# A change to a kernel

A Trainium2 kernel in raw Bass. Each change is traced through the code before it is run; then its result is given, and at the end why.

## The inputs

From the reference program:

~~~python
D_MODEL = 1024
BATCH = 1
SEQ = 256
DEPTH = 2
N_MIXERS = 2
HEAD_DIM = 64
MEM_LEN = 256
MEM_HEADS = 4
MIX_HEADS = D_MODEL // HEAD_DIM - MEM_HEADS
SWA_Q_HEADS = MIX_HEADS
SWA_KV_HEADS = MIX_HEADS // 4
WINDOW = 128
BLOCK = 128
DIFF_HEADS = MIX_HEADS // 2
DIFF_V_DIM = 2 * HEAD_DIM
N_EXPERTS = 64
TOP_K = 8
N_GROUPS = 8
TOPK_GROUPS = 4
EXPERT_HIDDEN = D_MODEL // 4
SHARED_HIDDEN = D_MODEL // 4
ROUTED_SCALE = 2.5
MOE_BLOCK = 256
DN_ALPHA = (2.0 * DEPTH) ** 0.25
DN_BETA = (8.0 * DEPTH) ** -0.25
LN_EPS = 1e-5
NEG = -1e30
kernel_name = 'hybrid_swa_sink_diffattn_memxattn_moe_deepnorm'
_drawn_inputs = setup_inputs
def setup_inputs(seed: int = 0) -> dict:
    key = jax.random.key(seed)
    ks = jax.random.split(key, 24)
    D = D_MODEL
    n_a = (DEPTH + 1) // 2
    n_b = DEPTH // 2
    sd = D ** -0.5
    nrm = lambda k, shape, scale: jax.random.normal(k, shape, jnp.float32) * scale
    qa, kva = SWA_Q_HEADS * HEAD_DIM, SWA_KV_HEADS * HEAD_DIM
    qb, vb = DIFF_HEADS * 2 * HEAD_DIM, DIFF_HEADS * DIFF_V_DIM
    mq = MEM_HEADS * HEAD_DIM
    w_in_a = jnp.concatenate([nrm(ks[0], (n_a, D, qa + kva), sd),
                              nrm(ks[1], (n_a, D, kva), sd * DN_BETA),
                              nrm(ks[2], (n_a, D, mq), sd)], axis=-1)
    w_in_b = jnp.concatenate([nrm(ks[3], (n_b, D, 2 * qb), sd),
                              nrm(ks[4], (n_b, D, vb), sd * DN_BETA),
                              nrm(ks[5], (n_b, D, mq), sd)], axis=-1)
    w_mem_kv = jnp.concatenate([nrm(ks[6], (DEPTH, D, mq), sd),
                                nrm(ks[7], (DEPTH, D, mq), sd * DN_BETA)], axis=-1)
    return {
        'x': nrm(ks[8], (BATCH, SEQ, D), 1.0),
        'mem': nrm(ks[9], (BATCH, MEM_LEN, D), 1.0),
        'w_in_a': w_in_a,
        'sinks': nrm(ks[10], (n_a, SWA_Q_HEADS), 0.5),
        'w_in_b': w_in_b,
        'lambda_qk': nrm(ks[11], (n_b, 4, HEAD_DIM), 0.1),
        'subln_g': 1.0 + nrm(ks[12], (n_b, DIFF_V_DIM), 0.02),
        'w_mem_kv': w_mem_kv,
        'w_out': nrm(ks[13], (DEPTH, D, D), sd * DN_BETA),
        'ln_g': 1.0 + nrm(ks[14], (DEPTH, 2, D), 0.02),
        'ln_b': nrm(ks[15], (DEPTH, 2, D), 0.02),
        'w_router': nrm(ks[16], (DEPTH, D, N_EXPERTS), sd),
        'router_bias': nrm(ks[17], (DEPTH, N_EXPERTS), 0.01),
        'w_gate': nrm(ks[18], (DEPTH, N_EXPERTS, D, EXPERT_HIDDEN), sd),
        'w_up': nrm(ks[19], (DEPTH, N_EXPERTS, D, EXPERT_HIDDEN), sd),
        'w_down': nrm(ks[20], (DEPTH, N_EXPERTS, EXPERT_HIDDEN, D), EXPERT_HIDDEN ** -0.5 * DN_BETA),
        'w_shared_gate': nrm(ks[21], (DEPTH, D, SHARED_HIDDEN), sd),
        'w_shared_up': nrm(ks[22], (DEPTH, D, SHARED_HIDDEN), sd),
        'w_shared_down': nrm(ks[23], (DEPTH, SHARED_HIDDEN, D), SHARED_HIDDEN ** -0.5 * DN_BETA),
    }
def setup_inputs(seed=0):
    import zlib
    import numpy as np
    out = dict(_drawn_inputs(seed))
    spreads = {}
    factors = {'sinks': 2.99, 'subln_g': 3.894}
    for name, (base, spread) in spreads.items():
        noise = np.random.default_rng([zlib.crc32(name.encode()), seed]).standard_normal(out[name].shape)
        drawn = base * np.exp(spread * noise) if base else spread * noise
        out[name] = __import__('jax').numpy.asarray(drawn.astype(out[name].dtype))
    for name, factor in factors.items():
        out[name] = (out[name] * factor).astype(out[name].dtype)
    return out
~~~

## The kernel

This version passes the check below. Parts that the changes do not touch are left out, as marked.

~~~python
import math
from contextlib import ExitStack
import numpy as np
import concourse.bass as bass
from concourse import mybir
F32 = mybir.dt.float32
BF16 = mybir.dt.bfloat16
F32R = mybir.dt.float32r
I32 = mybir.dt.int32
ALU = mybir.AluOpType
ACT = mybir.ActivationFunctionType
AX_X = mybir.AxisListType.X
P = 128
D = 1024
# ... lines 15 to 17 left out
DEPTH = 2
# ... lines 19 to 22 left out
NE = 64
NGROUP = 8
PER_GROUP = NE // NGROUP
TOPK_GROUPS = 4
HID = D // 4
# ... lines 28 to 31 left out
WINDOW = 128
KV_COLS = 2 * KV_HEADS * HD
KT = D // P
TT = SEQ // P
FT = HID // P
SLOTS = 64
TILE_SLOTS = SLOTS // TT
NO_SLOT = 1.0e6
RING = 4
PAIRS = NE // 2
UNROLL = RING // 2
MATRIX = KT * HID
REGION = 6
# ... lines 45 to 50 stand in the diff
RES_OCTET = RES_PAIR // OCT_PAIRS
HEADS_EARLY, HEADS_LATE = slice(0, 10), slice(10, 12)
MASKED = -1.0e32
BIG = 1.0e30
NBUF = 4
BATCH = 4
# ... lines 57 to 66 left out
def build_trunk(nc, x_in, xT_in, memT_in, w_in_a, sinks, w_in_b, lambda_qk, subln_g, w_mem_kv, w_out, ln_g, ln_b,
# ... lines 68 to 111 left out
    with ExitStack() as ctx:
        def sb(name, shape, dt=F32):
            return ctx.enter_context(nc.sbuf_tensor(name, shape, dt))
        named = {}
        def sem(name):
            if name not in named:
                named[name] = ctx.enter_context(nc.semaphore(name))
            return named[name]
# ... lines 120 to 129 left out
        work_at = nc.sbuf_base
# ... lines 131 to 133 left out
        def over(name, shape, at, dt=F32):
            return nc.alloc_sbuf_tensor_at(name, shape, dt, offset=at)
# ... lines 136 to 142 left out
        heads = over("heads", [P, TT, 768], xhalf_at + 8192)
        xg = work[:, 0:4096].rearrange("p (k s) -> p k s", k=KT)
# ... lines 145 to 155 stand in the diff
        scratch = acc[:].rearrange("p t n -> p (t n)")
# ... lines 157 to 164 left out
        ident_bf = sb("ident_bf", [P, P], BF16)
        ones = sb("ones", [P, P], BF16)
# ... lines 167 to 173 stand in the diff
        slots_in_tile = slot_no[:].rearrange("p (t s) -> p t s", s=TILE_SLOTS)
        lower = sb("lower", [P, NGROUP, NGROUP])
# ... lines 176 to 179 left out
        lamv = sb("lamv", [P, 8])
# ... lines 181 to 191 left out
        hsT = route[:].rearrange("p (f i) t e -> p f (i t e)", f=FT)
        top2 = sb("top2", [P, TT, NGROUP, 8])
        gsc = sb("gsc", [P, TT, NGROUP])
# ... lines 195 to 208 stand in the diff
        cmax = sb("cmax", [P, 1])
# ... lines 210 to 212 left out
        banks = [ctx.enter_context(nc.psum_tensor(f"bank{i}", [P, 512], F32)) for i in range(8)]
        yb = banks[0:2]
        sums = banks[4:8]
        up_bank, gate_bank = banks[2], banks[3]
        gather_bank = (0, 1, 2, 0, 1, 2, 0, 2)
        first_gather_bank = (0, 2, 1, 3, 0, 1, 2, 0)
        yend_bank = (yb[1][:, 0:256], gate_bank[:, 0:256])
# ... lines 220 to 228 left out
        def item_loads(it):
            l, name = it
            at = place_of[it]
# ... lines 232 to 252 left out
        def matrices(first, n=1):
# ... lines 254 to 322 left out
        def by_column(row):
            return row.rearrange("p (m k) -> p k m", k=KT)
        def by_chunk(row):
# ... lines 326 to 332 stand in the diff
        WARM = 17
        @block.sync
        def _(sp):
# ... lines 336 to 339 left out
            def load_part(it, part):
                dst, src = item_loads(it)[part]
                sp.dma_start(dst, src).then_inc(sem(f"landed_{it[1]}_{part}"), 16)
# ... lines 343 to 397 left out
            def last_up(l, units):
                sp.wait_ge(sem(f"hidden_{l}"), units)
                dst = matrices(matrix_at(1, 0, 1), 2).rearrange("p (e k n) -> p e k n", e=2, k=KT)
                src = w_up[l, PAIRS - 1].rearrange("p e (k n) -> p e k n", k=KT)
                for half in range(2):
                    ks = slice(half * KT // 2, (half + 1) * KT // 2)
                    sp.dma_start(dst[:, :, ks, :], src[:, :, ks, :]).then_inc(sem(f"up_landed{UNROLL + half}_{l}"), 16)
# ... lines 405 to 412 stand in the diff
                sp.sem_inc(sem(f"up_landed0_{l}"), 16)
                expert(l, 1, 0, 1)
            def load_up_apart(l):
                sp.dma_start(up_apart, by_k(w_up[l, 0, :, 0, :])).then_inc(sem(f"up_apart_{l}"), 16)
# ... lines 417 to 419 left out
            rows = [[(biasrow[:], router_bias.rearrange("(o a) b -> o a b", o=1).broadcast_to([P, DEPTH, NE])),
# ... lines 421 to 425 left out
            def load_rows(l):
                for dst, src in rows[l]:
                    sp.dma_start(dst, src).then_inc(sem("rows"), 16)
            def load_norm(n, extra):
                sp.wait_ge(sem(f"hidden_{n // 2}"), extra * PAIRS + (RES_PAIR + 1))
                row_pair(n)
            def row_pair(n):
                for i, w in enumerate((ln_g, ln_b)):
                    sp.dma_start(lnrow[:, i, :], w[n // 2, n % 2:n % 2 + 1, :].broadcast_to([P, D])).then_inc(sem(f"lnrow{n}"), 16)
            extra = None
            for l in range(DEPTH):
                for it in pre[l]:
                    if it[1] in before_it[l]:
                        used(sp, (l, before_it[l][it[1]]))
                    elif l > 0:
                        of_pair = 0 if place_of[it] >= REGION else 1
                        sp.wait_ge(sem(f"down_done_{l - 1}"), extra * NE + (NE - RING + 2 * of_pair + 2))
# ... lines 443 to 452 left out
                    if it == (0, "out0"):
                        load_rows(0)
                        for i, w in enumerate((ln_g, ln_b)):
                            sp.dma_start(lnrow[:, i, :], w[0, 0:1, :].broadcast_to([P, D])).then_inc(sem("lnrow0"), 16)
                        load_x()
                        pair(0, 0, 0, 2)
                    if it == (1, "in2"):
# ... lines 460 to 466 stand in the diff
                        for e in range(2):
# ... lines 468 to 538 left out
                with sp.If(extra > 0):
                    with sp.Fori(0, extra) as r:
# ... lines 541 to 544 left out
                            sp.sem_inc(sem(f"down_rest{e}_{l}"), 16)
# ... lines 546 to 551 stand in the diff
                            reload_down(l, before + UNROLL * i, i - 1, 1)
# ... lines 553 to 566 left out
            def store(t, cols):
                sp.dma_start(out[0, t * P:(t + 1) * P, cols], x[:, t, cols]).then_inc(sem("out"), 16)
# ... lines 569 to 577 left out
        def _(pool):
            made = sem("const")
            steps = 0
            def step(ins):
                nonlocal steps
                steps += 1
                ins.then_inc(made, 1)
                pool.wait_ge(made, steps)
            step(pool.memset(ident[:], 0.0))
            step(pool.affine_select(out=ident[:], in_=ident[:], compare_op=ALU.not_equal, fill=1.0, base=0,
                                    pattern=[[-1, P]], channel_multiplier=1))
            step(pool.tensor_copy(ident_bf[:], ident[:]))
            step(pool.memset(ones[:], 1.0))
            step(pool.affine_select(out=before[:], in_=ones[:], compare_op=ALU.is_gt, fill=0.0, base=0,
                                    pattern=[[1, P]], channel_multiplier=-1))
# ... lines 593 to 596 left out
            step(pool.affine_select(out=negdist[:], in_=negdist[:], compare_op=ALU.is_ge, fill=MASKED, base=P,
                                    pattern=[[-1, 2 * P]], channel_multiplier=1))
            step(pool.affine_select(out=negdist[:], in_=negdist[:], compare_op=ALU.is_ge, fill=MASKED,
                                    base=WINDOW - 1 - P, pattern=[[1, 2 * P]], channel_multiplier=-1))
# ... lines 601 to 610 stand in the diff
            step(pool.memset(eps[:], LN_EPS))
            assert steps == CONSTS
            for l in range(DEPTH):
                base = 0 if l == 0 else len(jobs[0])
# ... lines 615 to 661 left out
        def _(pe):
# ... lines 663 to 667 left out
            pe.wait_ge(sem("const"), IDENT)
# ... lines 669 to 677 left out
            def product(dst, pairs):
                for n, (a, b) in enumerate(pairs):
                    last = pe.matmul(dst, a, b, start=(n == 0), stop=(n == len(pairs) - 1))
                return last
# ... lines 682 to 685 left out
            for l in range(DEPTH):
# ... lines 687 to 874 left out
                        pe.wait_ge(sem("turned"), pbase + first_product(l, j))
# ... lines 876 to 885 left out
                    pe.wait_ge(sem("turned"), m0 + len(pair))
# ... lines 887 to 985 left out
                pe.wait_ge(sem("rows"), ROWS[l] * 16)
# ... lines 987 to 998 left out
                pe.wait_ge(sem("const"), CONSTS)
# ... lines 1000 to 1005 left out
                product(bank_at(g)[:, rank_columns[1]], [(ones[:], both)]).then_inc(sem("group"), 1)
# ... lines 1007 to 1009 left out
                def s_(name):
# ... lines 1011 to 1017 stand in the diff
                        if earlier:
                            chunk_out(O, earlier[-1])
                        if backs is None and k == 0:
                            pe.wait_ge(sem(f"shared_silu_{l}"), TT)
                        if backs is None and k in (1, 2):
                            pe.wait_ge(sem(f"shared_h_{l}"), k)
# ... lines 1024 to 1030 stand in the diff
                        for t in range(TT):
                            if backs is None and k == 0 and t == 1:
                                pe.wait_ge(sem("xhi"), TT * (l + 1))
                                pe.wait_ge(sem("xlo"), XLO * l + 2)
# ... lines 1035 to 1051 stand in the diff
                    b, first = j % 2, place == 0
                    pe.wait_ge(s_(f"gate_landed{2 * b}"), rs * 16 + 16)
                    if place == 1:
# ... lines 1055 to 1070 left out
                def up(U, j, rs, kept, r, place, by_halves=False):
                    b = j % 2
                    pe.wait_ge(s_("hT_ready"), U + 1)
                    pe.wait_ge(s_(f"up_landed{2 * b}"), rs * 16 + 16)
                    if not by_halves:
                        pe.wait_ge(s_(f"up_landed{2 * b + 1}"), rs * 16 + 16)
                    for e in range(2):
                        if kept:
                            pe.wait_ge(s_(f"kept_1{e}"), 16)
                    w = [up_view(b, e) for e in range(2)]
# ... lines 1081 to 1087 stand in the diff
                            pe.wait_ge(s_(f"up_landed{2 * b + 1}"), rs * 16 + 16)
                        for e in range(2):
                            last = pe.matmul(up_bank[slots_of(e), 0:HID], xg[:, k, slots_of(2 * j + e)], w[e][:, k, :],
                                             start=(k == 0), stop=(k == KT - 1))
                    last.then_inc(s_("hidden"), 1)
                def turn_h(U):
                    pe.wait_ge(s_("h_ready"), U + 1)
# ... lines 1095 to 1106 stand in the diff
                            w.append(resident_view(2, e))
                        else:
                            w.append(down_view(b, e))
                    pe.wait_ge(s_("hT_ready"), U + 2)
                    for half in range(2):
                        if half == 0:
                            pe.wait_ge(s_("xg_act"), 4 * gathers + 1)
                        else:
                            pe.wait_ge(s_("xg_dve"), 4 * gathers + 1)
                            pe.wait_ge(s_("back_ready"), turned + 1)
                            pe.wait_ge(s_("gcol_ready"), turned + 1)
# ... lines 1118 to 1135 stand in the diff
                    for e in range(2):
                        pe.wait_ge(s_(f"down_landed{2 * b + e}"), r * (STEPS * 16) + STEPS * 16)
                        w.append(down_view(b, e))
                    pe.wait_ge(s_("hT_ready"), U + 2)
                    for part, (dst, cols) in enumerate([(yb[0][:], slice(0, 512)), (yend_bank[0], slice(512, 768)),
# ... lines 1141 to 1143 left out
                                pe.wait_ge(s_(f"down_rest{e}"), r * 16 + 16)
# ... lines 1145 to 1183 stand in the diff
                    for q in ((), (0,), (1, 2, 3))[shared or 0]:
# ... lines 1185 to 1198 stand in the diff
                    for j in range(OCT_PAIRS):
                        unit(r, RES_OCTET, j, kept=(j == 0), kept_before=(j == 1))
                    with pe.Fori(RES_OCTET + 1, OCTETS - 1) as o:
                        for j in range(OCT_PAIRS):
                            unit(r, o, j)
# ... lines 1204 to 1210 stand in the diff
                    scatter_end(1).then_inc(s_("rounded"), 1)
                for n in (2, 0, 3, 1):
# ... lines 1213 to 1218 stand in the diff
            src = bank_at(G[0, f"k{n}"])
# ... lines 1220 to 1227 left out
        def _(act):
# ... lines 1229 to 1232 left out
            def copy(dst, src):
                return act.activation(dst, src, ACT.Copy)
            def scaled(dst, src):
                return act.activation(dst, src, ACT.Copy, scale=SCALE)
            for it, part in (((0, "in1"), 0), ((0, "in1"), 1), ((0, "in0"), 0), ((0, "in0"), 1)):
                dst, src = item_loads(it)[part]
                act.dma_start(dst, src).then_inc(sem(f"landed_{it[1]}_{part}"), 16)
# ... lines 1240 to 1242 left out
            for l in range(DEPTH):
# ... lines 1244 to 1299 left out
                        .then_inc(sem("turned"), 1)
# ... lines 1301 to 1347 left out
                def logit_exp(t):
                    g = G[l, f"logit{t}"]
                    filled(act, g)
                    act.activation(rsc[:, t, :], bank_at(g)[:, 0:NE], ACT.Exp, scale=-1.0).then_inc(read, 1)
# ... lines 1352 to 1358 left out
                def shared_out(t, r):
                    act.wait_ge(sem(f"shared_turned_{l}"), r * TT + (t + 1))
                    copy(hsT[:, :, t * P:(t + 1) * P], shared_hT.rearrange("p (f s) -> p f s", f=FT)).then_inc(sem(f"shared_hT_{l}"), 1)
                def s_(name):
                    return sem(f"{name}_{l}")
                def silu(U):
                    act.wait_ge(s_("gated"), U + 1)
                    act.activation(sg, gate_bank[:, 0:HID], ACT.Silu).then_inc(s_("silu"), 1)
# ... lines 1367 to 1408 stand in the diff
                act.sem_inc(s_("shared_hT"), 1)
                act.wait_ge(s_("routed"), 1)
# ... lines 1411 to 1419 stand in the diff
                    for j in range(OCT_PAIRS):
                        unit(r, OCTETS - 1, j, last=(j == OCT_PAIRS - 1), shared=j)
                act.activation(lamv[:, 7:8], eps[:], ACT.Sqrt)
                act.wait_ge(sem("x_summed"), l + 1)
                act.activation(passed, x[:, 1, :], ACT.Copy, scale=-1.0 / D, accum_out=mv[:, 1, 0:1]).then_inc(sem("mean_less"), 1)
                norm_std(2 * l + 1, 0)
                act.wait_ge(sem("mean_less"), l + 1)
                act.activation(passed, x[:, 1, :], ACT.Square, bias=mv[:, 1, 0:1], accum_out=mv[:, 1, 1:2]).then_inc(sem("stats"), 1)
                act.wait_ge(sem("stats"), TT * (2 * l + 1) + 2)
                act.activation(std[:, 1, :], mv[:, 1, 1:2], ACT.Sqrt, scale=1.0 / D, bias=eps[:]).then_inc(sem("std"), 1)
        @block.vector
        def _(dve):
# ... lines 1432 to 1438 left out
            def copy(dst, src):
                return dve.tensor_copy(dst, src)
# ... lines 1441 to 1462 left out
            for l in range(DEPTH):
# ... lines 1464 to 1493 left out
                    dve.wait_ge(sem("const"), CONSTS)
                else:
                    dve.wait_ge(sem("const"), CONSTS + GATE_STEPS + 1)
# ... lines 1497 to 1499 left out
                    dve.wait_ge(sem("rows"), ROWS[1] * 16)
# ... lines 1501 to 1599 left out
                dve.wait_ge(sem("rows"), ROWS[l] * 16)
# ... lines 1601 to 1631 left out
                def s_(name):
                    return sem(f"{name}_{l}")
                def equal(dst, slots, e, n, r):
                    dve.wait_ge(s_("slots_set"), r + 1)
                    shape = [P, TT, n, slots.shape[-1]]
# ... lines 1637 to 1645 stand in the diff
# ... lines 1646 to 1670 left out
                def gathered(O, bank_of_chunk=gather_bank):
# ... lines 1672 to 1730 stand in the diff
                    last_octet = True
                    for j in range(OCT_PAIRS):
# ... lines 1733 to 1778 left out
~~~

## The check

Each version is built for the chip and then run in the instruction-level simulator with its race detector on. The run must end, and the outputs must be finite and agree with the reference within bounds. A version can fail by a data race, a semaphore race, a deadlock, NaN or inf, wrong values, a read of memory that it has not written, or a refusal by the build. The simulator fills memory that was never written with NaN and refuses most reads of bytes that still belong to an earlier tile.

## Change 1, to the kernel above

~~~diff
--- before.py
+++ after.py
@@ -45,6 +45,8 @@
 STEPS = PAIRS // UNROLL
 OCTET = 8
 OCT_PAIRS = OCTET // 2
+QUAD = 4
+QUADS = NE // QUAD
 OCTETS = NE // OCTET
 RES_PAIR = 16
 RES_STEP = RES_PAIR // UNROLL
@@ -145,11 +147,10 @@
         hidrow = work[:, 4096:4352]
         hT = [work[:, c:c + 256].rearrange("p (f s) -> p f s", f=FT) for c in (4352, 4864)]
         sg = work[:, 4608:4864]
-        yhalf = over("yhalf", [P, 2, D], work_at + 4 * 5120, F32R)
         yend = [work[:, 5120 + c:5120 + c + 256] for c in (512, 768)]
         hot8 = over("hot8", [P, TT, OCTET * TILE_SLOTS], work_at + 4 * 7168, F32R)
-        back = [over(f"back{i}", [P, P], work_at + 4 * (8192 + P * i), F32R) for i in range(OCT_PAIRS)]
-        hot_tile = [over(f"hot_tile{i}", [P, TT, 2 * TILE_SLOTS], work_at + 4 * (8704 + 64 * i), BF16) for i in range(2)]
+        back = [over(f"back{i}", [P, TT, P], work_at + 4 * (8192 + TT * P * i), F32R) for i in range(OCT_PAIRS // 2)]
+        hot_tile = [over(f"hot_tile{i}", [P, TT, QUAD * TILE_SLOTS], work_at + 4 * (8704 + P * i), BF16) for i in range(2)]
         sgs = work[:, 3584:4096].rearrange("p (t n) -> p t n", t=TT)
         hsrow = work[:, 7680:8192].rearrange("p (t n) -> p t n", t=TT)
         shared_wd = acc[:]
@@ -167,7 +168,9 @@
         zeros = sb("zeros", [P, 512], BF16)
         before = sb("before", [P, P], BF16)
         negdist = over("negdist", [P, 2 * P], xhalf_at + 3072)
+        apart_at = nc.sbuf_base
         apart = sb("apart", [P, FT, D])
+        yhalf = [over(f"yhalf{t}", [P, 2, D], at, F32R) for t, at in enumerate((work_at + 4 * 5120, apart_at))]
         up_apart = work[:, 5120:7168].rearrange("p (k n) -> p k n", k=KT)
         iota0 = sb("iota0", [P, TT * TILE_SLOTS])
         slot_no = sb("slot_no", [P, TT * TILE_SLOTS])
@@ -195,14 +198,15 @@
         cmp1 = sb("cmp1", [P, TT, NGROUP, NGROUP])
         cmp2 = sb("cmp2", [P, TT, NGROUP, NGROUP])
         grank = sb("grank", [P, TT, NGROUP])
-        gmask = sb("gmask", [P, TT, NGROUP])
+        gmask = gsc
         goff = sb("goff", [P, TT, NGROUP])
         top8 = sb("top8", [P, TT, 8])
         chosen = sb("chosen", [P, TT, NE], BF16)
         gparts = sb("gparts", [P, TT, NE, 3], BF16)
         gcol = sb("gcol", [P, OCT_PAIRS])
-        own_block = sb("own_block", [P, 2 * TT, 3])
-        slot_parts = sb("slot_parts", [P, 2 * TT, 3])
+        own_block = sb("own_block", [P, TT, QUAD, 3])
+        slot_parts = cmp1[:].rearrange("p t g h -> p t (g h)")[:, :, 0:QUAD * 3]
+        gend = lamv[:, 5:6]
         gsum = sb("gsum", [P, TT])
         grec = sb("grec", [P, TT])
         rank = sb("rank", [P, TT, NE])
@@ -326,7 +330,7 @@
             return row.rearrange("p (k m) -> p k m", k=KT)
         block = ctx.enter_context(nc.Block())
         IDENT = 2
-        CONSTS = 15
+        CONSTS = 19
         GATE_STEPS = 6
         XLO = 3
         ROWS = (2, 5)
@@ -405,8 +409,9 @@
             def reload(l, units, i, b, kept=False):
                 reload_gate(l, units, i, b, kept)
                 reload_up(l, units, i, b, kept)
-            def next_down(l):
-                sp.dma_start(apart[:], w_down[l, 1, :, 1, :].rearrange("p (f n) -> p f n", f=FT)).then_inc(sem("down_apart"), 16)
+            def load_down_apart(l):
+                sp.dma_start(apart[:], w_down[l, 1, :, 1, :].rearrange("p (f n) -> p f n", f=FT)).then_inc(sem(f"up_apart_{l}"), 16)
+            def next_down_rest(l):
                 sp.sem_inc(sem(f"down_landed{RING - 1}_{l}"), 16)
                 expert(l, 1, RING - 1, 2)
             def next_up(l):
@@ -460,7 +465,8 @@
                         used(sp, (1, "in3"))
                         next_up(1)
                     if it == (l, "out1"):
-                        next_down(l)
+                        load_down_apart(l)
+                        next_down_rest(l)
                     if it == (l, "shared"):
                         expert(l, 0, 2, 1)
                     if it[1] == ("out0", "in2")[l]:
@@ -546,6 +552,7 @@
                         reload(l, before + 2, 0, 1)
                         reload_down(l, before + 1, 0, 0)
                         sp.wait_ge(sem(f"rounded_{l}"), r + 1)
+                        load_down_apart(l)
                         load_up_apart(l)
                         with sp.Fori(1, RES_STEP) as i:
                             reload(l, before + UNROLL * i + 1, i, 0)
@@ -601,10 +608,13 @@
             step(pool.iota(iota0[:], pattern=[[0, TT], [1, TILE_SLOTS]], base=1,
                            channel_multiplier=0, allow_small_or_imprecise_dtypes=True))
             step(pool.memset(own_block[:], 1.0))
-            step(pool.affine_select(out=own_block[:], in_=own_block[:], compare_op=ALU.is_ge, fill=0.0, base=0,
-                                    pattern=[[-TILE_SLOTS, 2 * TT], [0, 3]], channel_multiplier=1))
-            step(pool.affine_select(out=own_block[:], in_=own_block[:], compare_op=ALU.is_ge, fill=0.0, base=TILE_SLOTS - 1,
-                                    pattern=[[TILE_SLOTS, 2 * TT], [0, 3]], channel_multiplier=-1))
+            for first, block in ((0, own_block[:, 0]), (QUAD // 2, own_block[:, 1, 0:2]), (0, own_block[:, 1, 2:4])):
+                wide = block.shape[1]
+                row = first * TILE_SLOTS
+                step(pool.affine_select(out=block, in_=block, compare_op=ALU.is_ge, fill=0.0, base=-row,
+                                        pattern=[[-TILE_SLOTS, wide], [0, 3]], channel_multiplier=1))
+                step(pool.affine_select(out=block, in_=block, compare_op=ALU.is_ge, fill=0.0, base=row + TILE_SLOTS - 1,
+                                        pattern=[[TILE_SLOTS, wide], [0, 3]], channel_multiplier=-1))
             step(pool.memset(lower[:], 1.0))
             step(pool.affine_select(out=lower[:], in_=lower[:], compare_op=ALU.is_gt, fill=0.0, base=0,
                                     pattern=[[1, NGROUP], [-1, NGROUP]], channel_multiplier=0))
@@ -1011,7 +1021,7 @@
                     return sem(f"{name}_{l}")
                 def chunk_out(O, c):
                     pe.wait_ge(s_(("xg_act", "xg_dve")[c % 2]), 4 * O + c // 2 + 2)
-                def gather(O, backs, bank_of_chunk=gather_bank):
+                def gather(O, backs, bank_of_chunk=gather_bank, hTs=None):
                     pe.wait_ge(s_("hot8_ready"), O + 1)
                     for k in range(KT):
                         earlier = [c for c in range(k) if bank_of_chunk[c] == bank_of_chunk[k]]
@@ -1024,7 +1034,7 @@
                         if backs is None and k == KT // 2:
                             pe.wait_ge(sem("xlo"), XLO * (l + 1))
                         if k == 2 and backs is not None:
-                            pe.wait_ge(s_("hT_ready"), backs)
+                            pe.wait_ge(s_("hT_ready"), hTs)
                         if k == 1 and backs is not None:
                             pe.wait_ge(s_("back_ready"), backs + 1)
                             pe.wait_ge(s_("gcol_ready"), backs + 1)
@@ -1035,17 +1045,21 @@
                             last = product(banks[bank_of_chunk[k]][:, t * 256:(t + 1) * 256],
                                            [(xhalf[:, part, t, k * P:(k + 1) * P], hot8[:, t, :]) for part in range(2)])
                         last.then_inc(s_("gathered"), 1)
-                def turn_back(U, e, b):
-                    pe.wait_ge(s_("hot_ready"), U + 1)
-                    pe.wait_ge(s_("back_ready"), U + 1)
-                    pe.wait_ge(s_("gcol_ready"), U + 1)
-                    hots = hot_tile[b][:].rearrange("p t s -> p (t s)")
-                    product(banks[1][:, 128:140], [(hots, gparts[:, :, bass.ds(e, 2), :].rearrange("p t e i -> p t (e i)"))])
-                    pe.transpose(banks[1][:, 0:64].bitcast(BF16), hots, ident_bf[:]).then_inc(s_("hot_used"), 1)
+                def turn_back(Q, e, q):
+                    pe.wait_ge(s_("hot_ready"), Q + 1)
+                    pe.wait_ge(s_("back_ready"), Q + 1)
+                    pe.wait_ge(s_("gcol_ready"), Q + 1)
+                    for t in range(TT):
+                        hots = hot_tile[q][:, t, :]
+                        product(banks[1][:, P + 12 * t:P + 12 * t + 12],
+                                [(hots, gparts[:, t, bass.ds(e, QUAD), :].rearrange("p e i -> p (e i)"))])
+                        last = pe.transpose(banks[1][:, 64 * t:64 * t + 64].bitcast(BF16), hots, ident_bf[:])
+                    last.then_inc(s_("hot_used"), 1)
                 def slots_of(e, t=None):
                     first, n = (e * SLOTS, SLOTS) if t is None else (e * SLOTS + t * TILE_SLOTS, TILE_SLOTS)
                     return slice(first, first + n)
-                def rows_of(t, e=None):
+                def rows_of(odd, t, e=None):
+                    t = t ^ odd
                     first, n = (t * 2 * TILE_SLOTS, 2 * TILE_SLOTS) if e is None else ((2 * t + e) * TILE_SLOTS, TILE_SLOTS)
                     return slice(first, first + n)
                 def gate(U, O, j, rs, kept, place):
@@ -1081,7 +1095,7 @@
                     if kept:
                         w = [resident_view(1, e) for e in range(2)]
                     if place == 0:
-                        pe.wait_ge(s_("up_apart"), r * 16 + 16)
+                        pe.wait_ge(s_("up_apart"), r * 32 + 32)
                         w[0] = up_apart
                     for k in range(KT):
                         if by_halves and k == KT // 2:
@@ -1095,12 +1109,12 @@
                     for f in range(FT):
                         last = pe.transpose(hT_bank[:, f * P:(f + 1) * P], hidrow[:, f:HID:FT], ident[:])
                     last.then_inc(s_("h_turned"), 1)
-                def down(U, b, rs, gathers, turned, kept, is_apart):
+                def down(U, b, rs, gathers, turned, kept, is_apart, r):
                     w = []
                     for e in range(2):
                         pe.wait_ge(s_(f"down_landed{2 * b + e}"), rs * 16 + 16)
                         if is_apart and e == 1:
-                            pe.wait_ge(sem("down_apart"), (l + 1) * 16)
+                            pe.wait_ge(s_("up_apart"), r * 32 + 32)
                             w.append(apart)
                         elif kept and kept_down(l, e):
                             pe.wait_ge(s_(f"kept_2{e}"), 16)
@@ -1118,18 +1132,20 @@
                         for f in range(FT):
                             for t in range(TT):
                                 for e in range(2):
-                                    last = pe.matmul(yb[half][rows_of(t, e), :], hT[b][:, f, slots_of(e, t)],
+                                    last = pe.matmul(yb[half][rows_of(b, t, e), :], hT[b][:, f, slots_of(e, t)],
                                                      w[e][:, f, half * 512:half * 512 + 512], start=(f == 0), stop=(f == FT - 1))
                         last.then_inc(s_("down_done"), 1)
-                def scatter_half(half, b):
+                def scatter_half(half, q, odd, place_of_tile):
                     for n in range(2):
                         for t in range(TT):
-                            pe.matmul(sums[2 * t + half][:], back[b][rows_of(t), :],
-                                      yhalf[rows_of(t), n, half * 512:half * 512 + 512], start=False, stop=False)
+                            rows = rows_of(odd, t)
+                            pe.matmul(sums[2 * t + half][:], back[q][rows, t, :],
+                                      yhalf[place_of_tile[t]][rows, n, half * 512:half * 512 + 512], start=False, stop=False)
                 def scatter_end(i):
                     for t in range(TT):
-                        last = pe.matmul(sums[2 * t + 1][:, i * 256:(i + 1) * 256], back[OCT_PAIRS - 1][rows_of(t), :].bitcast(F32),
-                                         yend[i][rows_of(t), :], start=False, stop=False)
+                        rows = rows_of(1, t)
+                        last = pe.matmul(sums[2 * t + 1][:, i * 256:(i + 1) * 256], back[1][rows, t, :].bitcast(F32),
+                                         yend[i][rows, :], start=False, stop=False)
                     return last
                 def down_last(r, U, b):
                     w = []
@@ -1145,39 +1161,49 @@
                         for f in range(FT):
                             for t in range(TT):
                                 for e in range(2):
-                                    last = pe.matmul(dst[rows_of(t, e), :], hT[b][:, f, slots_of(e, t)], w[e][:, f, cols],
+                                    last = pe.matmul(dst[rows_of(b, t, e), :], hT[b][:, f, slots_of(e, t)], w[e][:, f, cols],
                                                      start=(f == 0), stop=(f == FT - 1))
                         if part == 1:
                             last.then_inc(s_("end_ready"), 1)
                         else:
                             last.then_inc(s_("down_done"), 1)
-                def scatter(U, b):
+                def scatter(U, q, odd, place_of_tile):
                     pe.wait_ge(s_("y_parted"), 2 * U + 2)
                     for half in range(2):
-                        scatter_half(half, b)
-                def unit(r, o, j, place=3, last=False, kept=False, kept_before=False, shared=None):
+                        scatter_half(half, q, odd, place_of_tile)
+                def scatter_quad(U, q):
+                    pe.wait_ge(s_("y_parted"), 2 * U + 2)
+                    for half in range(2):
+                        for t in range(TT):
+                            for n in range(2):
+                                pe.matmul(sums[2 * t + half][:], back[q][:, t, :], yhalf[t][:, n, half * 512:half * 512 + 512],
+                                          start=False, stop=False)
+                def unit(r, o, j, place=3, last=False, kept=False, kept_before=False, shared=None, early=False):
                     O = r * OCTETS + o
                     U = O * OCT_PAIRS + j
                     b = j % 2
                     rs = 2 * O + j // 2
+                    turned = 2 * O + (1, 1, 2, 2)[j]
                     if shared in (1, 2):
                         pe.wait_ge(sem(f"shared_hT_{l}"), r * TT + (shared + 1))
                     gate(U, O, j, rs, kept, place)
-                    if place == 0:
-                        pe.wait_ge(sem("const"), CONSTS + (GATE_STEPS + 1) * l + GATE_STEPS)
-                        turn_back(r * PAIRS, 0, 0)
                     if last:
-                        scatter(U - 2, j - 2)
-                        down(U - 1, 1 - b, 2 * O + (j - 1) // 2, O + 1, U + 1, False, False)
+                        scatter_quad(U - 2, 0)
+                        down(U - 1, 1 - b, 2 * O + (j - 1) // 2, O + 1, 2 * O + 2, False, False, r)
                         up(U, j, rs, kept, r, place, by_halves=True)
-                        scatter(U - 1, j - 1)
+                        scatter(U - 1, 1, 0, (0, 1))
                         turn_h(U)
                         down_last(r, U, b)
                         return
                     up(U, j, rs, kept, r, place)
-                    if place > 1:
-                        scatter(U - 2, (j - 2) % OCT_PAIRS)
-                    turn_back(U + 1, OCTET * o + 2 * j + 2, 1 - b)
+                    if place in (2, 3) and early:
+                        scatter(U - 2, 0, b, (0, 0))
+                    elif b == 1 and not early:
+                        scatter_quad(U - 2, 1 - j // 2)
+                    if place == 0:
+                        pe.wait_ge(sem("const"), CONSTS + (GATE_STEPS + 1) * l + GATE_STEPS)
+                    if b == 0:
+                        turn_back(2 * O + j // 2, OCTET * o + 2 * j, j // 2)
                     turn_h(U)
                     if shared in (0, 1):
                         shared_turn(shared, r)
@@ -1185,14 +1211,14 @@
                         shared_down(q, r)
                     ahead = j == OCT_PAIRS - 1
                     if ahead:
-                        gather(O + 1, U + 2)
+                        gather(O + 1, turned, hTs=U + 2)
                     if place > 0:
-                        down(U - 1, 1 - b, 2 * O + (j - 1) // 2, O + 1 + ahead, U + 2, kept_before, place == 2)
+                        down(U - 1, 1 - b, 2 * O + (j - 1) // 2, O + 1 + ahead, turned, kept_before, place == 2, r)
                 pe.wait_ge(sem("xlo"), XLO * l + 1)
                 with pe.Fori(0, rounds) as r:
                     gather(r * OCTETS, None, first_gather_bank)
                     for j in range(OCT_PAIRS):
-                        unit(r, 0, j, place=j)
+                        unit(r, 0, j, place=j, early=True)
                     with pe.Fori(1, RES_OCTET) as o:
                         for j in range(OCT_PAIRS):
                             unit(r, o, j)
@@ -1204,7 +1230,7 @@
                     for j in range(OCT_PAIRS):
                         unit(r, OCTETS - 1, j, last=(j == OCT_PAIRS - 1), shared=(j if j < OCT_PAIRS - 1 else None))
                     pe.wait_ge(s_("y_parted"), r * (2 * PAIRS) + (2 * PAIRS - 1))
-                    scatter_half(0, OCT_PAIRS - 1)
+                    scatter_half(0, 1, 1, (0, 0))
                     pe.wait_ge(s_("y_first"), r * (2 * PAIRS) + 2 * PAIRS)
                     scatter_end(0)
                     pe.wait_ge(s_("y_parted"), r * (2 * PAIRS) + 2 * PAIRS)
@@ -1213,6 +1239,9 @@
                     pe.matmul(sums[n][:, 0:2], zeros[:, 0:P], zeros[:, 0:2], start=False, stop=True).then_inc(s_("summed"), 1)
         def by_expert(row):
             return row.rearrange("p (e t s) -> p t e s", t=TT, s=TILE_SLOTS)
+        def tile_rows(j):
+            half = P // TT
+            return [(slice(h * half, (h + 1) * half), h ^ j % 2, 2 * (j // 2) + (h ^ j % 2)) for h in range(2)]
         def by_tile(bank):
             return bank[:].rearrange("p (t e s) -> p t e s", t=TT, s=TILE_SLOTS)
         def kv_heads(eng, copy, n):
@@ -1367,42 +1396,48 @@
                 def hT_out(U, b):
                     act.wait_ge(s_("h_turned"), U + 1)
                     copy(hT[b], hT_bank.rearrange("p (f s) -> p f s", f=FT)).then_inc(s_("hT_ready"), 1)
-                def y_out(U, j):
-                    act.wait_ge(s_("gcol_ready"), U + 2)
+                def y_out(O, j, early):
+                    U = O * OCT_PAIRS + j
+                    act.wait_ge(s_("gcol_ready"), 2 * O + j // 2 + 2)
                     for half in range(2):
+                        part = slice(half * 512, half * 512 + 512)
                         act.wait_ge(s_("down_done"), 2 * U + half + 1)
-                        act.activation(yhalf[:, 0, half * 512:half * 512 + 512], yb[half][:], ACT.Copy, scale=gcol[:, j:j + 1])\
-                           .then_inc(s_("y_first"), 1)
+                        for rows, t, g in tile_rows(j):
+                            last = act.activation(yhalf[0 if early else t][rows, 0, part], yb[half][rows, :], ACT.Copy,
+                                                  scale=gcol[rows, g:g + 1])
+                        last.then_inc(s_("y_first"), 1)
                 def y_end(r, U):
-                    act.wait_ge(s_("gcol_ready"), U + 2)
                     act.wait_ge(s_("down_done"), 2 * U + 1)
-                    act.activation(yhalf[:, 0, 0:512], yb[0][:], ACT.Copy, scale=gcol[:, OCT_PAIRS - 1:OCT_PAIRS]).then_inc(s_("y_first"), 1)
+                    act.activation(yhalf[0][:, 0, 0:512], yb[0][:], ACT.Copy, scale=gend).then_inc(s_("y_first"), 1)
                     act.wait_ge(s_("end_ready"), r + 1)
-                    act.activation(yend[0], yend_bank[0], ACT.Copy, scale=gcol[:, OCT_PAIRS - 1:OCT_PAIRS]).then_inc(s_("y_first"), 1)
+                    act.activation(yend[0], yend_bank[0], ACT.Copy, scale=gend).then_inc(s_("y_first"), 1)
                 def gathered(O, bank_of_chunk=gather_bank):
                     for k in range(0, KT, 2):
                         act.wait_ge(s_("gathered"), KT * O + k + 2)
                         copy(by_expert(xg[:, k, :]), by_tile(banks[bank_of_chunk[k]])).then_inc(s_("xg_act"), 1)
-                def back_out(U, b):
-                    act.wait_ge(s_("hot_used"), U + 3)
-                    copy(back[b][:], banks[1][:, 0:64].bitcast(BF16)).then_inc(s_("back_ready"), 1)
-                def unit(r, o, j, first=False, last=False, shared=None):
+                def back_out(Q, q):
+                    act.wait_ge(s_("hot_used"), Q + 3)
+                    copy(back[q][:].rearrange("p t n -> p (t n)"), banks[1][:, 0:P].bitcast(BF16)).then_inc(s_("back_ready"), 1)
+                def unit(r, o, j, early=False, last=False, shared=None):
                     O = r * OCTETS + o
                     U = O * OCT_PAIRS + j
                     silu(U)
                     if last:
-                        y_out(U - 1, (j - 1) % OCT_PAIRS)
+                        y_out(O, j - 1, False)
                         hT_out(U, j % 2)
                         y_end(r, U)
                         return
-                    back_out(U + 1, (j + 1) % OCT_PAIRS)
+                    if j % 2 == 0:
+                        back_out(2 * O + j // 2, j // 2)
                     hT_out(U, j % 2)
                     if shared in (0, 1):
                         shared_out(shared, r)
                     if j == OCT_PAIRS - 1:
                         gathered(O + 1)
-                    if not first:
-                        y_out(U - 1, (j - 1) % OCT_PAIRS)
+                    if j > 0:
+                        y_out(O, j - 1, early and j < 3)
+                    elif not early:
+                        y_out(O - 1, OCT_PAIRS - 1, False)
                 act.sem_inc(s_("xg_act"), 1)
                 act.sem_inc(s_("back_ready"), 1)
                 act.sem_inc(s_("hT_ready"), 1)
@@ -1411,9 +1446,8 @@
                 rounds = act.value_load(nround_i[0:1, l:l + 1], min_val=0, max_val=3) + 1
                 with act.Fori(0, rounds) as r:
                     gathered(r * OCTETS, first_gather_bank)
-                    back_out(r * PAIRS, 0)
                     for j in range(OCT_PAIRS):
-                        unit(r, 0, j, first=(j == 0))
+                        unit(r, 0, j, early=True)
                     with act.Fori(1, OCTETS - 1) as o:
                         for j in range(OCT_PAIRS):
                             unit(r, o, j)
@@ -1637,9 +1671,16 @@
                     slots = slots.rearrange("p t (u s) -> p t u s", u=1).broadcast_to(shape)
                     ranks = rank[:, :, bass.ds(e, n)].rearrange("p t (e o) -> p t e o", o=1).broadcast_to(shape)
                     return dve.tensor_tensor(dst.rearrange("p t (e s) -> p t e s", e=n), slots, ranks, ALU.is_equal)
-                def one_hot(U, e, b, r):
-                    dve.wait_ge(s_("hot_used"), U + 1)
-                    equal(hot_tile[b][:], slots_in_tile, e, 2, r).then_inc(s_("hot_ready"), 1)
+                def one_hot(Q, e, q, r):
+                    dve.wait_ge(s_("hot_used"), Q + 1)
+                    dve.wait_ge(s_("slots_set"), r + 1)
+                    for t, place, first, n in ((0, 0, 0, QUAD), (1, 0, 2, 2), (1, 2, 0, 2)):
+                        shape = [P, n, TILE_SLOTS]
+                        slots = slots_in_tile[:, t, :].rearrange("p (u s) -> p u s", u=1).broadcast_to(shape)
+                        ranks = rank[:, t, bass.ds(e + first, n)].rearrange("p (e o) -> p e o", o=1).broadcast_to(shape)
+                        dst = hot_tile[q][:, t, place * TILE_SLOTS:(place + n) * TILE_SLOTS]
+                        last = dve.tensor_tensor(dst.rearrange("p (e s) -> p e s", e=n), slots, ranks, ALU.is_equal)
+                    last.then_inc(s_("hot_ready"), 1)
                 def one_hot8(O, e, r):
                     dve.wait_ge(s_("gathered"), KT * O + 1)
                     equal(hot8[:], slots_in_tile, e, OCTET, r).then_inc(s_("hot8_ready"), 1)
@@ -1672,59 +1713,67 @@
                     for k in range(1, KT, 2):
                         dve.wait_ge(s_("gathered"), KT * O + k + 2)
                         copy(by_expert(xg[:, k, :]), by_tile(banks[bank_of_chunk[k]])).then_inc(s_("xg_dve"), 1)
-                def slot_gates(U, j):
-                    dve.wait_ge(s_("back_ready"), U + 2)
-                    dve.scalar_tensor_tensor(out=slot_parts[:].rearrange("p b i -> p (b i)"), in0=banks[1][:, 128:140], scalar=1.0,
-                                             in1=own_block[:].rearrange("p b i -> p (b i)"), op0=ALU.mult, op1=ALU.mult,
-                                             accum_out=gcol[:, j:j + 1]).then_inc(s_("gcol_ready"), 1)
+                def slot_gates(Q, q):
+                    dve.wait_ge(s_("back_ready"), Q + 2)
+                    for t in range(TT):
+                        last = dve.scalar_tensor_tensor(out=slot_parts[:, t, :], in0=banks[1][:, P + 12 * t:P + 12 * t + 12], scalar=1.0,
+                                                        in1=own_block[:, t].rearrange("p e i -> p (e i)"), op0=ALU.mult, op1=ALU.mult,
+                                                        accum_out=gcol[:, 2 * q + t:2 * q + t + 1])
+                    last.then_inc(s_("gcol_ready"), 1)
                 def hidden(U):
                     dve.wait_ge(s_("silu"), U + 1)
                     dve.wait_ge(s_("hidden"), U + 1)
                     dve.tensor_tensor(hidrow, sg, up_bank[:, 0:HID], ALU.mult).then_inc(s_("h_ready"), 1)
-                def y_out(U, j):
-                    dve.wait_ge(s_("gcol_ready"), U + 2)
+                def y_out(O, j, early):
+                    U = O * OCT_PAIRS + j
+                    dve.wait_ge(s_("gcol_ready"), 2 * O + j // 2 + 2)
                     for half in range(2):
                         part = slice(half * 512, half * 512 + 512)
                         dve.wait_ge(s_("y_first"), 2 * U + half + 1)
-                        dve.scalar_tensor_tensor(out=yhalf[:, 1, part], in0=yb[half][:], scalar=gcol[:, j:j + 1],
-                                                 in1=yhalf[:, 0, part].bitcast(F32), op0=ALU.mult, op1=ALU.subtract)\
-                           .then_inc(s_("y_parted"), 1)
+                        for rows, t, g in tile_rows(j):
+                            y = yhalf[0 if early else t]
+                            last = dve.scalar_tensor_tensor(out=y[rows, 1, part], in0=yb[half][rows, :], scalar=gcol[rows, g:g + 1],
+                                                            in1=y[rows, 0, part].bitcast(F32), op0=ALU.mult, op1=ALU.subtract)
+                        last.then_inc(s_("y_parted"), 1)
                 def y_end(U):
-                    dve.wait_ge(s_("gcol_ready"), U + 2)
                     dve.wait_ge(s_("y_first"), 2 * U + 1)
-                    dve.scalar_tensor_tensor(out=yhalf[:, 1, 0:512], in0=yb[0][:], scalar=gcol[:, OCT_PAIRS - 1:OCT_PAIRS],
-                                             in1=yhalf[:, 0, 0:512].bitcast(F32), op0=ALU.mult, op1=ALU.subtract)\
+                    dve.scalar_tensor_tensor(out=yhalf[0][:, 1, 0:512], in0=yb[0][:], scalar=gend,
+                                             in1=yhalf[0][:, 0, 0:512].bitcast(F32), op0=ALU.mult, op1=ALU.subtract)\
                        .then_inc(s_("y_parted"), 1)
                     dve.wait_ge(s_("down_done"), 2 * U + 2)
-                    dve.tensor_scalar(yend[1], yend_bank[1], gcol[:, OCT_PAIRS - 1:OCT_PAIRS], None, ALU.mult).then_inc(s_("y_parted"), 1)
-                def unit(r, o, j, first=False, last=False):
+                    dve.tensor_scalar(yend[1], yend_bank[1], gend, None, ALU.mult).then_inc(s_("y_parted"), 1)
+                def unit(r, o, j, early=False, last=False):
                     O = r * OCTETS + o
                     U = O * OCT_PAIRS + j
-                    b = j % 2
                     if last:
-                        y_out(U - 1, (j - 1) % OCT_PAIRS)
+                        y_out(O, j - 1, False)
+                        for rows, t, g in tile_rows(j):
+                            dve.tensor_copy(gend[rows], gcol[rows, g:g + 1])
                         hidden(U)
                         dve.memset(hsrow, 0.0).then_inc(s_("shared_rest"), 1)
                         dve.tensor_scalar(slot_no[:], slot_no[:], float(TILE_SLOTS), None, ALU.add).then_inc(s_("slots_set"), 1)
                         one_hot8(O + 1, 0, r + 1)
-                        one_hot(U + 1, 0, 0, r + 1)
+                        one_hot(2 * O + 2, 0, 0, r + 1)
                         y_end(U)
                         return
-                    one_hot(U + 1, OCTET * o + 2 * j + 2, 1 - b, r)
+                    if j % 2 == 1:
+                        one_hot(2 * O + j // 2 + 1, OCTET * o + 2 * j + 2, 1 - j // 2, r)
                     hidden(U)
-                    slot_gates(U + 1, (j + 1) % OCT_PAIRS)
+                    if j % 2 == 0:
+                        slot_gates(2 * O + j // 2, j // 2)
                     if j == 0 and not last_octet:
                         one_hot8(O + 1, OCTET * o + OCTET, r)
                     if j == OCT_PAIRS - 1:
                         gathered(O + 1)
-                    if not first:
-                        y_out(U - 1, (j - 1) % OCT_PAIRS)
+                    if j > 0:
+                        y_out(O, j - 1, early and j < 3)
+                    elif not early:
+                        y_out(O - 1, OCT_PAIRS - 1, False)
                 with dve.Fori(0, rounds) as r:
                     last_octet = False
                     gathered(r * OCTETS, first_gather_bank)
-                    slot_gates(r * PAIRS, 0)
                     for j in range(OCT_PAIRS):
-                        unit(r, 0, j, first=(j == 0))
+                        unit(r, 0, j, early=True)
                     with dve.Fori(1, OCTETS - 1) as o:
                         for j in range(OCT_PAIRS):
                             unit(r, o, j)
~~~

### Trace

1. The hunks in order.
 - Constants: `QUAD`, `QUADS`.
 - SBUF: `back` becomes 2 × [P,TT,P], `hot_tile` [P,TT,128], and `yhalf` a list whose second tensor lies on `apart`. `gmask` aliases `gsc`, `slot_parts` aliases `cmp1`, and `gend` is `lamv[:,5:6]`.
 - `CONSTS` goes from 15 to 19; `own_block` is built by six selects.
 - SP: `load_down_apart` increments `up_apart_l` and is repeated per round.
 - PE: `turn_back` per quad, `rows_of` with parity, `scatter`/`scatter_quad`, `down` wait counts, `unit` reordered.
 - ACT: `y_out` by row halves, `back_out` per quad.
 - DVE: `one_hot`, `slot_gates`, `y_out`, `y_end`, `unit` per quad.

2. Addresses. `back0` starts at word 8192, `back1` at 8448, and they end at 8704. `hot_tile` is 2×128 BF16 = 512 bytes = 128 words, at 8704 and 8832, ending at 8960. The old pair held 64 words each and ended at 8832, so 128 more words of `work` are used; its length stands in left-out lines. `yhalf[1]` is 2×1024 words, and `apart` is FT·D = 2048 words, an exact fit.

3. `CONSTS`: two selects become six, so 15+4 = 19. For `own_block` tile 0, partition p in block p//32 gives experts 0..3. For tile 1, blocks 2:4 take rows 0 to 63 and blocks 0:2 take rows 64 to 127. `one_hot` places experts 2,3 at columns 0 to 63 and 0,1 at 64 to 127 for t=1. These agree.

4. Does `tile_rows` match? j=0: rows 0:64 are tile 0, g=0, and rows 64:128 are tile 1, g=1. j=1: rows 0:64 are tile 1, g=1, and rows 64:128 are tile 0, g=0. PE `rows_of(b,t,e)` with t^odd writes the same rows. After an even and an odd unit each `yhalf[t]` is full, so `scatter_quad` reads filled rows.

5. Quad counters. `hot_used` starts at 2 (its old waits are U+1 and U+3). `one_hot(Q)` at Q+1 needs `turn_back(Q-2)`, so the two tiles alternate. DVE j=1 makes Q=2O+1, e=8o+4, q=1; j=3 makes Q=2O+2, q=0. PE turns 2O at j=0 and 2O+1 at j=2. `turned` is 2O+1 for j=0,1 and 2O+2 for j=2,3, and `back_ready >= turned+1` is reached by `back_out(2O)` or `back_out(2O+1)` plus the initial one. No cycle appears.

6. Can `yhalf[1]` overwrite `apart` before its reader? The reader is unit 1's `down`, issued at place 2. `early and j < 3` keeps units 0 and 1 in `yhalf[0]`; unit 2's `y_out` writes `yhalf[1]` after `down_done >= 2*2+1`, later in PE order. The Trainium skill's TensorE page states that matmuls complete in program order, so this closes. The next round's load follows `rounded`. In layer 1 the load stands at item "out1"; its wait is chosen by a left-out table. Both loads share `up_apart_l`, but only the full 32 per round is awaited.

7. Is `yhalf` rewritten before a scatter reads it? At o=1, `scatter_quad(U-2, 1)` at j=1 precedes `down(U-1)`, whose `down_done` gates the next ACT write. At j=3 `scatter_quad(U-2, 0)` likewise precedes unit 2's `down`. Closed.

8. `gend`: DVE copies it before `hidden(U)`. ACT `y_end` follows `down_done`, which follows `turn_h` and so `h_ready`. The DVE queue is strict FIFO, so `h_ready` covers the copies, and DVE's own read in `y_end` follows its wait for `y_first`. Whether column 5 of `lamv` holds something else is not printed.

9. Now the waits lost with the old scatter. Old unit order was `up`, then for place > 1 `scatter(U-2, ...)` with `pe.wait_ge(s_("y_parted"), 2 * U + 2)` for that earlier unit, then `turn_back`, `turn_h`, `down(U-1)`. New non-early even units have no scatter, hence no `y_parted` wait. What did it guard? `yb = banks[0:2]`, so `banks[1]`, which `turn_back` writes, is `yb[1]`, read by both `y_out`s.

10. First the `down(U-1)` write of `yb` in an even unit. It comes after `turn_h(U)`, whose `h_ready >= U+1` needs DVE `hidden(U)`. DVE issues `y_out(U-2)` in its unit U-1, before `hidden(U)`, and it had waited for ACT's `y_first`. That write is ordered.

11. Next `turn_back` in the same unit, which precedes `turn_h(U)`. Take r=0, o=1, j=2: O=1, U=6. PE unit 5 issued `down(4)`, filling `yb[1]` and raising `down_done` to 10. Unit 4 is read by ACT `y_out` (wait `down_done >= 10` for half 1) and DVE `y_out` (wait `y_first >= 10`, then `in0=yb[half]`, increment of `y_parted` to 10).

12. PE then runs `gate(6)`, `up(6)`, `turn_back(3, 12, 1)`. Each printed wait, against DVE order in unit 5 (`one_hot(3)`, `hidden(5)`, `y_out` of unit 4):
 - `hot_ready >= 4`: met by `one_hot(3)`, before `y_out`.
 - `back_ready >= 4`: initial 1 plus `back_out(0..2)`, the last in ACT unit 4.
 - `gcol_ready >= 4`: `slot_gates(2)` in DVE unit 4.
 - `hT_ready >= 7` in `up`: ACT `hT_out(5)`, which ACT issues before `y_out` of unit 4.
 - Landed semaphores come from SP, which waits for neither `y_first` nor `y_parted`.
 None implies `y_first` 10 or `y_parted` 10.

13. Could another chain help? The latest `y_parted` wait is in unit 5, `scatter_quad(3, 1)`, for value 8. ACT `silu(6)` and DVE `hidden(6)` follow unit 4's reads, but PE awaits their results only in `turn_h(6)`, after `turn_back`. Part of `gate` is left out; its bank, `banks[3]`, is already free through `h_ready >= 6` from `turn_h(5)`, so its operands call for no `y_parted` wait.

14. Other trips. At j=0, o=1 (U=4), `turn_back(2)` follows `down(2)`; ACT and DVE run `gathered` and then `y_out` of unit 2 in their unit 3, and `hot_ready >= 3` comes from before that. The same gap exists. In early place 2 the scatter's `y_parted >= 2` wait does precede `turn_back`, and place 0 has no `yb` output pending in round 0. So the gap begins at octet 1 and recurs in even units.

15. Footprint: transposes write words 0 to 127 of `banks[1]` and products write words 128 to 151, over all 128 partitions. The half-1 reads cover words 0 to 511. The bytes overlap, and the Trainium skill's PSUM page also makes a TensorE write beside a ScalarE or VectorE read of one bank and quadrant a collision.

16. Weighing: the layout, parity and counters trace consistently. The fault is the unordered `turn_back` write to `banks[1]` against the `y_out` reads, present in every layer from octet 1. Unseen doubts (`lamv` column 5, the "out1" wait, the part of `gate` left out) rank below it. The forecast is a data race in PSUM.

Verdict before the run: it fails with a data race (chance of passing: 14 in 100).

### Result

The version failed with a data race.

~~~text
PsumBankConflict: PSUM bank conflict (core 0): PE WRITE(bank1) and the earlier DVE READ(bank1) both use PSUM bank 1, partitions 0-31, and nothing orders them: the earlier instruction is DVE instruction #218 and engine PE is only synchronized with DVE instructions through #215.
Prior Instruction I-8594 : DVE TensorScalarPtr wait:S[y_first_0]>=R[DVE_tmp_8591] out=[dt.float32r@yhalf0_63_set+1536:[[2048, 64], [1, 512]]] in=[dt.float32@bank1_set:[[512, 64], [1, 512]], dt.float32@gcol_set+2:[[4, 64], [1, 1]], dt.float32@yhalf0_63_set+512:[[2048, 64], [1, 512]]] op0=AluOpType.mult reverse0=False op1=AluOpType.subtract reverse1=False apply_transpose=False is_tensor_scalar_addr=False is_scalar_tensor_tensor=True is_tensor_tensor_scan=False negate_second_output=False 
Current Instruction I-2340 :  PE Matmult out=[dt.float32@bank1_set+128:[[512, 128], [1, 12]]] in=[dt.bfloat16@gparts_set:R[PE_tmp_2338][[384, 128], [1, 12]], dt.bfloat16@hot_tile0_53_set:[[256, 128], [1, 128]]] start_tensor_calc=True stop_tensor_calc=True tile_size=(128, 128) tile_position=(0, 0) 
~~~

## Trying a fix

Step 14's j=0 case (with 11 and 15): `gcol+2` and 64 partitions on the prior DVE line make it unit 2's `y_out`, half 1; `bank1_set+128` and `hot_tile0` on the current PE line make it `turn_back(2)`. Non-early even units need a `y_parted` wait.

~~~diff
--- before.py
+++ after.py
@@ -1201,4 +1201,6 @@
                     elif b == 1 and not early:
                         scatter_quad(U - 2, 1 - j // 2)
+                    elif not early:
+                        pe.wait_ge(s_("y_parted"), 2 * (U - 2) + 2)
                     if place == 0:
                         pe.wait_ge(sem("const"), CONSTS + (GATE_STEPS + 1) * l + GATE_STEPS)
~~~

`y_parted >= 2*(U-2)+2` follows both DVE reads, and through `y_first` the ACT reads, before `turn_back` writes `banks[1]`. Those reads need `down(U-2)`, issued one PE unit earlier, so no cycle appears. Early place 2 already has this wait through `scatter`, and place 0 follows the round-end wait. What remains at risk is hidden behind the first error: column 5 of `lamv`, the longer `hot_tile` and the layer 1 load of `apart`. Chance of passing: 83 in 100.

The patched version passed the check.

The run confirms that the missing `y_parted` wait was the fault and that none of the doubts in the forecast made the check fail; the patched version was not run on a chip. It cures the fault: the awaited count is that of the second half, the read of `banks[1]`. The overlap that it takes away, of `turn_back` with the end of `y_out` in non-early even units, was the fault itself; `turn_h(U)` behind it already had to wait for `hidden(U)`, which DVE runs after that `y_out`.

## Why change 1 failed

The deciding rule comes from the message and the Trainium skill's PSUM page: a TensorE write and a VectorE or ScalarE read of one bank and quadrant need ordering between them. Before the change, `scatter(U - 2, …)` ran ahead of `turn_back` wherever `place > 1`, and its `y_parted` wait supplied that order. A run on a chip could be harmed: accesses that meet raise a collision error, and an early write destroys words 0 to 151 not yet read.

The trace in hindsight. Steps 9 and 11 to 15 decided it, and they hold: the `y_parted` wait left with the scatter, and no remaining wait replaced it. Step 11 worked the pair at U=6; the reported pair is the one in step 14, at U=4, where 2·2+2=6 is the missing value. Steps 2, 6, 8 and 13 rested partly on left-out lines (the length of `work`, the "out1" wait, `lamv` column 5, part of `gate`). The message shows that nothing unseen in `gate` orders the U=4 pair. The patched version keeps the layout, the `apart` overlay and `gend` and passes, so the check raises nothing there.

To carry over. When a change moves a consumer such as `scatter` to fewer loop trips, list the waits inside it and check what else they ordered on the trips that no longer run it. Here that is a later write to a shared PSUM bank against every engine that reads the bank; another wait may supply the order, and where none does, adding one restores it, as here.
